# A change to a kernel

A Trainium2 kernel in raw Bass. Each change is traced through the code before it is run; then its result is given, and at the end why.

## The inputs

From the reference program:

~~~python
D_MODEL = 1024
BATCH = 1
SEQ = 256
DEPTH = 2
N_EVEN = (DEPTH + 1) // 2
N_ODD = DEPTH // 2
HEAD_DIM = 64
CONV_W = 3
A_W = D_MODEL // 2
B_W = D_MODEL - A_W
POOL_WINDOWS = (2, 4, 8, 16)
N_POOL = len(POOL_WINDOWS)
POOL_G = B_W // N_POOL
EV_IN_W = 3 * A_W + B_W
MIX_W = A_W + B_W
H_FOX = D_MODEL // (2 * HEAD_DIM)
H_MOBA = D_MODEL // (2 * HEAD_DIM)
H_ATT = H_FOX + H_MOBA
ATT_W = H_ATT * HEAD_DIM
OD_IN_W = 3 * ATT_W + H_FOX
ATTN_SCALE = HEAD_DIM ** -0.5
FOX_Q_BLOCK = 128
MOBA_BLOCK = 256
MOBA_TOPK = 3
MOBA_Q_CHUNK = 32
T5_BUCKETS = 32
T5_MAX_DIST = 128
FORGET_BIAS_INIT = 2.0
D_FF = 2816
RMS_EPS = 1e-6
GRID_W = 64
CTX_LEN = 256
N_MIXERS = 2
N_A = (DEPTH + 1) // 2
N_B = DEPTH // 2
MLA_HEADS = 8
QK_NOPE = 128
QK_ROPE = 64
V_DIM = 128
QK_DIM = QK_NOPE + QK_ROPE
Q_LORA = 384
KV_LORA = 256
ROPE_THETA = 10000.0
Q_BLOCK = 128
GM_CHUNK = 128
GM_GROUPS = 8
GM_HALF = 2 * D_MODEL
GM_GROUP_DIM = GM_HALF // GM_GROUPS
FFN_HIDDEN = 4 * D_MODEL
N_MOD = 6
def setup_inputs(seed=0):
    out = dict(first_inputs(seed))
    for name, value in second_inputs(seed + 1).items():
        if name != "x":
            out[name + "_2"] = value
    return out
def setup_inputs(seed=0):
    import zlib
    import numpy as np
    out = dict(_drawn_inputs(seed))
    spreads = {}
    factors = {'ffn_conv_b': 7.127,
     'ctx_2': 3.587,
     'norm_mix_g_2': 3.264,
     'mla_q_a_norm_2': 8.0,
     'mla_kv_a_norm_2': 8.0,
     'mla_q_norm_2': 8.0,
     'mla_k_norm_2': 8.0,
     'gm_ln_g_2': 5.544,
     'gm_ln_b_2': 24.295,
     'gm_bs_2': 5.722,
     'norm_ffn_g_2': 4.521}
    for name, (base, spread) in spreads.items():
        noise = np.random.default_rng([zlib.crc32(name.encode()), seed]).standard_normal(out[name].shape)
        drawn = base * np.exp(spread * noise) if base else spread * noise
        out[name] = jnp.asarray(drawn.astype(out[name].dtype))
    for name, factor in factors.items():
        out[name] = (out[name] * factor).astype(out[name].dtype)
    return out
~~~

## The kernel

This version passes the check below. Parts that the changes do not touch are left out, as marked.

~~~python
from contextlib import ExitStack
import concourse.bass as bass
from concourse import mybir
F32 = mybir.dt.float32
F32R = mybir.dt.float32r
ALU = mybir.AluOpType
ACT = mybir.ActivationFunctionType
AX = mybir.AxisListType
P = 128
S = 256
TT = S // P
D = 1024
KB = D // P
FF = 2816
FFB = FF // P
HID = 4096
GMH = 2048
EPS = 1e-6
SLOTS = 4
SLOT_W = 2048
HD = 64
HEADS = 16
FOX = 8
MH = 8
NOPE, ROPE, VD = 128, 64, 128
QKD = NOPE + ROPE
QL, KVL = 384, 256
# ... lines 28 to 36 left out
ROW = {}
# ... lines 38 to 43 left out
class Aff:
    def __init__(self, c, reg=None, k=0):
        self.c, self.reg, self.k = c, reg, k
    def __add__(self, n):
        return Aff(self.c + n, self.reg, self.k)
    def __sub__(self, n):
        return self + (-n)
    def __mul__(self, n):
        return Aff(self.c * n, self.reg, self.k * n)
def val(x):
    if not isinstance(x, Aff):
        return x
    return x.c if x.reg is None else x.reg * x.k + x.c
def build(nc, I, out):
    ctx = ExitStack()
    with ctx:
        def sb(name, shape, dt=F32):
            return ctx.enter_context(nc.sbuf_tensor(name, shape, dt))
        def sem(name):
            return ctx.enter_context(nc.semaphore(name))
# ... lines 64 to 70 stand in the diff
        acc = sb("acc", [P, 5, 1024])
        work = sb("work", [P, 7424])
        cst = sb("cst", [P, C_ALL])
# ... lines 74 to 79 left out
        wf = sb("wf", [P, KB, 8])
        zf = sb("zf", [P, 5, 16])
        rs = sb("rs", [P, 40])
# ... lines 83 to 89 stand in the diff
        causal = cst[:, C_MASK:C_MASK + P]
# ... lines 91 to 94 left out
        def wk(a, n):
            return work[:, a:a + n]
        hs = wk(0, 2048).rearrange("p (t d) -> p t d", t=TT)
        xf = wk(4096, 2048).rearrange("p (k t) -> p k t", k=KB)
        xn_hi3 = xn_hi[:, :].rearrange("p (k t) -> p k t", k=KB)
        xn_lo3 = xn_lo[:, :].rearrange("p (k t) -> p k t", k=KB)
# ... lines 101 to 104 left out
            return vec[:, c:c + 1]
# ... lines 106 to 111 stand in the diff
            v = kview(w)
            return lambda j: v[:, :, bass.ds(val(j * stride + c0), n)]
# ... lines 114 to 120 left out
        def add(src, kb, n, at=0):
# ... lines 122 to 130 left out
        T_POOL = len(width)
# ... lines 132 to 154 left out
        R_STEPS = HID // 256
# ... lines 156 to 172 left out
        T_QK = len(width)
# ... lines 174 to 180 left out
        T_ODO = len(width)
# ... lines 182 to 191 left out
        T_HEAD = len(width)
# ... lines 193 to 207 left out
        GM_STEPS = GMH // 256
        T_GM = add_paired(f_src(gm_w), t_src(I["gm_w_out_2"][0], 2), GM_STEPS)
        T_RELU1 = add_paired(*relu_sources(1), R_STEPS, I["ffn_w1_2"][1])
        N_TILES = len(width)
# ... lines 212 to 222 stand in the diff
        spare = width[T_HEAD]
# ... lines 224 to 226 left out
        la_qst = w_hi[s_r][:, spare + 512:spare + 768]
# ... lines 228 to 233 stand in the diff
        U_FFN1 = U_FFN0 + 16
        U_BC1 = U_FFN1 + 32
        U_RELU0 = U_BC1 + 3
        U_BC2 = U_RELU0 + 32
        U_GM = U_BC2 + 5
        U_RELU1 = U_GM + 8
        U_BC3 = U_RELU1 + 8
        stage = wk(6144, ROW_TILES * P).rearrange("p (r c) -> p r c", r=ROW_TILES)
        row_pieces, at = [], 0
        for name, n in ROWS:
            src = I[name]
            if name.endswith(("q_norm_2", "k_norm_2")):
                src = src[0:1, 0:P]
            else:
                while len(src.shape) > 1:
                    src = src.rearrange("a b -> (a b)") if len(src.shape) == 2 else src.rearrange("a b c -> (a b c)")
                src = src.rearrange("(r c) -> r c", c=P)
# ... lines 251 to 256 left out
        hi_done, lo_done, w_used = sem("hi_done"), sem("lo_done"), sem("w_used")
        side_full = [sem(f"side_full{i}") for i in range(SLOTS)]
        side_used = sem("side_used")
        in_h = [sem(f"in_h{t}") for t in range(TT)]
        part_hi, part_lo = sem("part_hi"), sem("part_lo")
        in_rows_b = sem("in_rows_b")
        first_rows = [x for x in row_pieces if x[0] == 0]
        later_rows = [x for x in row_pieces if x[0]]
        in_cst, in_rows, in_small = sem("in_cst"), sem("in_rows"), sem("in_small")
        vec_ps, vec_ready, cs_ready = sem("vec_ps"), sem("vec_ready"), sem("cs_ready")
        rb_ready, half_ready, rows_ps, rows_sb, rows_out = sem("rb_ready"), sem("half_ready"), sem("rows_ps"), sem("rows_sb"), sem("rows_out")
        bias_in, ctx_in = sem("bias_in"), sem("ctx_in")
        h_ready, sq_done, rstd_ready = sem("h_ready"), sem("sq_done"), sem("rstd_ready")
        hs_ready, xt_ps, xf_ready = sem("hs_ready"), sem("xt_ps"), sem("xf_ready")
        xn_ready = sem("xn_ready")
        fold_done, sel_ready, ada_ps, mod_ready = sem("fold_done"), sem("sel_ready"), sem("ada_ps"), sem("mod_ready")
        all_out = sem("all_out")
# ... lines 274 to 285 stand in the diff
                   "head_kv", "kqlo", "values", "a_rstd", "kn", "qpe", "kq_ps", "kq", "s_ps", "max", "exp", "p", "t_ps", "pt_a", "pt_d",
                   "o_ps", "ohi", "a_ready")
        GM = group("gm", "v", "sq", "rstd", "norm", "ws_in", "ws_ps", "ws", "bs_in", "u", "vs", "m_ps",
# ... lines 289 to 311 left out
        HEAD = {n: k for k, n in enumerate(["ev", "ffn0", "od", "ffn1", "relu0", "relu1"])}
# ... lines 313 to 329 left out
        def f_at(j, steps):
            if j < 3:
                return j
            return 2 * j - 1 if j < steps - 1 else 2 * j - 2
# ... lines 334 to 421 left out
        def _(act):
            def split(t):
                t = t if isinstance(t, Aff) else Aff(t)
                if t.c >= N_TILES:
                    return
                s, w = t.c % SLOTS, width[t.c]
                act.wait_ge(raw_full[s], val(Aff(landed[t.c], t.reg, t.k * 16 // SLOTS)))
                if t.c >= SLOTS:
                    act.wait_ge(w_used, val(t - (SLOTS - 1)))
                nc.scalar.activation(w_hi[s][:, 0:w], raw[s][:, 0:w], ACT.Copy).then_inc(hi_done, 1)
# ... lines 432 to 485 left out
            def head_copy(name, tile):
                k = HEAD[name]
                act.wait_ge(head_t, k + 1)
                nc.scalar.activation(wk(0, 512), ps[0][:, :], ACT.Copy).then_inc(head_cp, 1)
                act.wait_ge(w_used, tile + 2)
# ... lines 491 to 496 stand in the diff
                nc.scalar.activation(w_hi[t % SLOTS][:, 0:w], raw[t % SLOTS][:, 0:w], ACT.Copy).then_inc(part_hi, 1)
                nc.scalar.activation(w_hi[t % SLOTS][:, w:2 * w], raw[t % SLOTS][:, w:2 * w], ACT.Copy).then_inc(hi_done, 1)
# ... lines 499 to 588 left out
            norm("od", lambda b: col("mix_norm_g", 8 + b), late=(T_QK + 2, T_QK + 3))
# ... lines 590 to 600 stand in the diff
                if j == 3:
# ... lines 602 to 606 left out
            def at_exp(i):
                act.wait_ge(AT["max"], 2 * i + 2)
                s, c = at_sb[i % 4], 32 + 4 * (i % 4)
                src = s if i < FOX else at_bank(i)
# ... lines 611 to 760 left out
            split(T_WO + 4)
# ... lines 762 to 777 stand in the diff
                        split(f + 4)
# ... lines 779 to 791 stand in the diff
            norm("gm", lambda b: mod[:, 24 + b:25 + b], lambda b: mod[:, 16 + b:17 + b], late=(T_GMV + 2, T_GMV + 3))
            gm_v = wk(0, 4096).rearrange("p (t d) -> p t d", t=TT)
            for c in range(4):
                act.wait_ge(w_used, T_GMV + 2 * c + 2)
                for t in range(TT):
# ... lines 797 to 808 stand in the diff
                c = 512 * gm_slot(j)
                nc.scalar.activation(a_hi[:, c:c + 512], gm_t[par], ACT.Copy).then_inc(GM["ahi"], 1)
                if j < 2 or j == GM_STEPS - 1:
# ... lines 812 to 814 left out
            act.wait_ge(GM["ws"], 2)
# ... lines 816 to 848 left out
        la_kpe = acc[:, 2, 0:KT * ROPE].rearrange("p (t d) -> p t d", t=KT)
        la_rot = acc[:, 2, 256:256 + TT * ROPE].rearrange("p (t d) -> p t d", t=TT)
# ... lines 851 to 857 stand in the diff
        @block.vector
        def _(dve):
# ... lines 860 to 864 left out
            def split(t):
                t = t if isinstance(t, Aff) else Aff(t)
                if t.c >= N_TILES:
                    return
                s, w = t.c % SLOTS, width[t.c]
# ... lines 870 to 875 stand in the diff
                    c = RCOL[name] + t
                    nc.vector.tensor_scalar(hs[:, t, :], src[:, t, :], rstd[:, c:c + 1], None, ALU.mult).then_inc(hs_ready, 1)
# ... lines 878 to 917 left out
            def ada(s, slot, kb, also=None):
                s = s if isinstance(s, Aff) else Aff(s)
                tile = side[:, s.c % SLOTS, :]
                dve.wait_ge(side_full[s.c % SLOTS], val(Aff(16 * (s.c // SLOTS + 1), s.reg, s.k * 4)))
                if kb.reg is None and kb.c == 0:
                    if also is not None:
                        nc.vector.tensor_scalar(acc[:, also, :], tile, cs[:, 8:9], None, ALU.mult)
                    nc.vector.tensor_scalar(acc[:, slot, :], tile, cs[:, 0:1], None, ALU.mult).then_inc(side_used, 1)
                    return
                if also is not None:
                    nc.vector.scalar_tensor_tensor(acc[:, also, :], tile, cs[:, bass.ds(val(kb + 8), 1)], acc[:, also, :],
                                                   ALU.mult, ALU.add)
                nc.vector.scalar_tensor_tensor(acc[:, slot, :], tile, cs[:, bass.ds(val(kb), 1)], acc[:, slot, :],
                                               ALU.mult, ALU.add).then_inc(side_used, 1)
# ... lines 932 to 942 left out
            def shift_cols(dst, sums, layer, comp):
                return nc.vector.tensor_tensor(mod[:, dst:dst + 8], sums, bias_cols(layer, comp), ALU.add)
            def gain_cols(dst, sums, layer, comp, g):
                chain(shift_cols(dst, sums, layer, comp))
                return nc.vector.scalar_tensor_tensor(mod[:, dst:dst + 8], mod[:, dst:dst + 8], 1.0, g, ALU.add, ALU.mult)
# ... lines 948 to 1016 left out
                nc.vector.tensor_tensor(a_lo[:, c], ev_y, a_hi[:, c].bitcast(F32), ALU.subtract).then_inc(EV["a_ready"], 1)
# ... lines 1018 to 1045 left out
                    nc.vector.tensor_tensor(f_p, ps[bank + 1][:, :], f_s, ALU.mult).then_inc(g["prod"], 1)
# ... lines 1047 to 1049 left out
                    nc.vector.tensor_tensor(a_lo[:, c], f_p, a_hi[:, c].bitcast(F32), ALU.subtract).then_inc(g["a_ready"], 1)
# ... lines 1051 to 1100 left out
            def at_scores(i):
                dve.wait_ge(AT["s_ps"], i + 1)
                s, bank = at_sb[i % 4], at_bank(i)
                if i < FOX:
                    f = [zf[:, 4, 8 * t + i:8 * t + i + 1] for t in range(TT)]
                    nc.vector.scalar_tensor_tensor(s[:, 0:P], bank[:, 0:P], f[0], causal, ALU.add, ALU.add).then_inc(AT["s_sb"], 1)
                    nc.vector.tensor_scalar(s[:, P:2 * P], bank[:, P:2 * P], f[1], None, ALU.add).then_inc(AT["s_sb"], 1)
# ... lines 1108 to 1115 left out
            boundary("od", late=(T_QK + 2, T_QK + 3))
# ... lines 1117 to 1122 stand in the diff
                nc.vector.tensor_tensor(zf[:, 0, 8 * t:8 * t + 8], ps[7][:, 8 * t:8 * t + 8], bf[:, :], ALU.add).then_inc(AT["z"], 1)
            dve.wait_ge(AT["z"], 2)
            chain(nc.vector.tensor_scalar(zf[:, 2, :], zf[:, 0, :], 0.0, None, ALU.min))
# ... lines 1126 to 1143 stand in the diff
            dve.wait_ge(rows_out, 16)
            for i in range(4):
                at_scores(i)
            dve.wait_ge(ada_ps, 1)
# ... lines 1148 to 1152 left out
            gain_cols(24, sums[:, 8:16], 0, 1, g_mix).then_inc(mod_ready, 1)
# ... lines 1154 to 1329 left out
            boundary("relu0", acc[:, 0, :], bank0=0, late=(T_RELU0 + 2, T_RELU0 + 3))
            g_mix1 = vec[:, ROW["norm_mix_g_2"] + 8:ROW["norm_mix_g_2"] + 16]
# ... lines 1332 to 1357 stand in the diff
                    step(Aff(j), j % 2, Aff(base + j), 2 if j == 2 else 0, Aff(0) if j == 2 else None)
# ... lines 1359 to 1363 left out
                for j in range(3 if n else 9, R_STEPS):
                    step(Aff(j), j % 2, Aff(base + f_at(j, R_STEPS)), 0 if j == 14 else 1, Aff(j - 2) if j <= 9 else None)
                    if n == 0 and 9 < j < 13:
                        fold((0, 1, 3)[j - 10], wk(0, 1024), wk(1024 + 32 * (j - 10), 32), 3 if j == 12 else None)
# ... lines 1368 to 1375 stand in the diff
                for t in range(TT):
                    dve.wait_ge(GM["v"], 2 * c + t + 1)
                    at = 40 + 24 * t + 6 * c
                    nc.vector.bn_stats(st[:, at:at + 6], gm_v[:, t, 512 * c:512 * c + 512]).then_inc(GM["sq"], 1)
# ... lines 1380 to 1382 left out
            dve.wait_ge(GM["ws_ps"], 1)
            for c in range(2):
                nc.vector.tensor_copy(gm_wst[:, 512 * c:512 * c + 512], ps[6 + c][:, :]).then_inc(GM["ws"], 1)
# ... lines 1386 to 1395 left out
            def gm_norm(q):
                vv = [gm_v[:, t, 512 * q:512 * q + 512] for t in range(TT)]
                units = [U_BC2 + 1 + 2 * (q // 2) + m for m in range(2)]
# ... lines 1399 to 1403 left out
                if q % 2:
                    last.then_inc(side_used, 1)
                    dve.wait_ge(side_used, units[0] + 1)
# ... lines 1407 to 1410 left out
                if q % 2:
                    last.then_inc(side_used, 1)
                    dve.wait_ge(side_used, units[1] + 1)
# ... lines 1414 to 1416 left out
            def gm_slice(j):
# ... lines 1418 to 1423 stand in the diff
                    .then_inc(GM["t"], 1)
                if j + 1 < GM_STEPS:
                    gm_slice(j + 1)
                if 2 <= j < GM_STEPS - 1:
# ... lines 1428 to 1434 stand in the diff
                if j == GM_STEPS - 1:
                    fold(0, acc[:, 1, :], wk(6656, 32), 4)
                if j < 2 or j == GM_STEPS - 1:
                    split(f + 4)
                if 3 <= j < 6:
                    for kb in range(3 * j - 9, min(3 * j - 6, KB)):
                        if kb:
                            dve.wait_ge(side_used, U_GM + kb)
# ... lines 1443 to 1453 stand in the diff
            gm_step(2)
# ... lines 1455 to 1459 left out
            def relu1_mods():
                dve.wait_ge(ada_ps, 7)
                gain_cols(40, ps[3][:, 0:8], 1, 4, g_ffn1).then_inc(mod_ready, 1)
# ... lines 1463 to 1468 left out
        def _(pe):
            def parts(s, c, n):
                return w_hi[s][:, c:c + n], w_lo[s][:, c:c + n]
            def f_tile(t, bank, fresh=None, mid=None):
                t = t if isinstance(t, Aff) else Aff(t)
                pe.wait_ge(lo_done, val(t + 1))
                for b in range(2):
                    o = ps[bank][:, b * S:b * S + S]
                    if b and mid is not None:
                        mid()
                    for k in range(KB):
                        if fresh is not None and b == 0 and k % 2 == 0:
                            pe.wait_ge(xn_ready, XN[fresh] + k // 2 + 1)
                        hi, lo = parts(t.c % SLOTS, k * 256 + b * P, P)
# ... lines 1483 to 1488 stand in the diff
                pe.wait_ge(lo_done, val(t + 1))
                cuts = [(c, min(512, n - c)) for c in range(0, n, 512)]
                for m, k in enumerate(blocks):
                    for tt in range(TT):
                        xh, xl = (y[:, k, tt * P:tt * P + P] for y in x)
                        begin, end = first and m == 0, last and m == len(blocks) - 1
# ... lines 1495 to 1504 left out
            def t_half(tiles, tt, bank, n, x, fresh=None, mid=None, free=True):
                for i, (t, blocks) in enumerate(tiles):
                    if tt == 0:
                        pe.wait_ge(lo_done, t + 1)
                    for m, k in enumerate(blocks):
                        if mid is not None and mid[0] == (i, m):
                            mid[1]()
                        if fresh is not None and k % 2 == 0:
                            pe.wait_ge(xn_ready, XN[fresh] + 4 * tt + k // 2 + 1)
                        xh, xl = (y[:, k, tt * P:tt * P + P] for y in x)
                        hi, lo = parts(t % SLOTS, m * n, n)
                        o = ps[bank][:, 0:n]
                        nc.tensor.matmul(o, xh, hi, start=i == 0 and m == 0, stop=False)
                        nc.tensor.matmul(o, xh, lo, start=False, stop=False)
                        last = nc.tensor.matmul(o, xl, hi, start=False, stop=i == len(tiles) - 1 and m == len(blocks) - 1)
                    if tt == 1 and free:
                        last.then_inc(w_used, 1)
                return last
# ... lines 1523 to 1555 left out
            def transposes(name, t):
                for c in range(2):
                    pe.wait_ge(hs_ready, HS[name] + 2 * t + c + 1)
                    for m in range(4):
                        b = 4 * c + m
                        last = nc.tensor.transpose(ps[bank_of(name, t, c)][:, m * P:m * P + P], hs[:, t, b * P:b * P + P], ident)
                    last.then_inc(xt_ps, 1)
# ... lines 1563 to 1596 left out
            def head_out(name):
                for tt in range(TT):
                    pe.wait_ge(head_cp, 2 * HEAD[name] + tt + 1)
                    for i in range(2):
                        for b in range(2):
                            c = 512 * tt + 256 * i + P * b
                            last = nc.tensor.transpose(ps[2 + i][:, b * S + tt * P:b * S + tt * P + P], wk(c, P), ident)
                last.then_inc(head_ps, 1)
            def fold_out(red, bank, c0=0):
                parts4 = red.rearrange("p (b m) -> p m b", m=4)
                n = parts4.shape[2]
                for m in range(4):
                    last = nc.tensor.matmul(ps[bank][32 * m:32 * m + 32, c0:c0 + n], sel, parts4[:, m, :], start=True, stop=True)
                return last
# ... lines 1611 to 1660 left out
            def gated(n, base, after):
# ... lines 1662 to 1690 left out
                pe.wait_ge(g["a_ready"], G_STEPS - 2)
                t_tile(base + 4 * G_STEPS - 6, (0, 1), False, False)
                if n == 1:
                    pe.wait_ge(g["prod"], G_STEPS)
                    norm("ctx")
                def ready(i):
                    pe.wait_ge(g["a_ready"], G_STEPS - 1 + i)
                t_tail([(base + 4 * G_STEPS - 5, (2, 3)), (base + 4 * G_STEPS - 4, (4, 5))], False, ready, after)
# ... lines 1699 to 1709 stand in the diff
                            last = nc.tensor.matmul(ps[7][:, 8 * t:8 * t + 8], xf[:, k, t * P:t * P + P], wf[:, k, :],
                                                    start=k == 0, stop=k == KB - 1)
# ... lines 1712 to 1721 left out
            def at_scores(i):
# ... lines 1723 to 1735 left out
                qk = [(at_bank(n), at_qk[HD * (n % 2):HD * (n % 2) + HD, n // 2, :], at_qk[HD * (n % 2):HD * (n % 2) + HD, 8 + n // 2, :])
# ... lines 1737 to 1758 left out
            def out_piece(tile, tt, blocks, begin=False, free=False):
                for m, k in blocks:
                    xh, xl = (y[:, k, tt * P:tt * P + P] for y in (a_hi3, a_lo3))
                    for x_part, w_part in ((xh, 0), (xh, 1), (xl, 0)):
                        for c in range(2):
                            w = parts(tile % SLOTS, m * D + 512 * c, 512)[w_part]
                            last = nc.tensor.matmul(ps[2 * tt + c][:, :], x_part, w,
# ... lines 1766 to 1776 stand in the diff
                if j == 1:
                    pe.wait_ge(sel_ready, 1)
                    pe.wait_ge(fold_done, 1)
                    pe.wait_ge(AT["s_sb"], 12)
                    fold_out(od_red, 3, 384).then_inc(ada_ps, 1)
            for i in range(0, HEADS, 2):
# ... lines 1783 to 1786 left out
                if i + 4 < HEADS:
# ... lines 1788 to 1796 stand in the diff
                at_sums(i)
            pe.wait_ge(lo_done, T_ODO + 2)
            out_piece(T_ODO + 1, 0, ((0, 2), (1, 3)))
            out_piece(T_ODO + 1, 1, ((0, 2), (1, 3)), free=True)
            def od_ready(i):
# ... lines 1802 to 1808 stand in the diff
                pe.wait_ge(LA["kscaled"], KT)
                for b in range(2):
                    for t in range(KT):
# ... lines 1812 to 1826 stand in the diff
            cqt = [y[:, 1024:1792].rearrange("p (k t) -> p k t", k=3) for y in (xn_hi, xn_lo)]
            def la_project(i, x, nk, tiles, base, n, where, fresh=None):
                for m in tiles:
                    for k in range(nk):
                        if fresh is not None and m == 0:
                            pe.wait_ge(LA["l_ready"], fresh + k)
                        hi, lo = parts((T_HEAD + i) % SLOTS, base + k * n, n)
# ... lines 1834 to 1938 left out
            def la_ready(i):
# ... lines 1940 to 1950 stand in the diff
                        w = base + 3
                    elif j.reg is None and j.c == R_STEPS - 3:
                        w = base + 2 * R_STEPS - 3
                    else:
                        w = j * 2 + (base + 2)
# ... lines 1956 to 1962 stand in the diff
# ... lines 1963 to 1966 left out
# ... lines 1967 to 1980 stand in the diff
            relu(0, T_RELU0, "gm")
            for c in range(4):
                if c == 2:
# ... lines 1984 to 1990 stand in the diff
                    for g in range(8):
                        last = nc.tensor.transpose(ps[6 + g // 4][:, (g % 4) * P:(g % 4) * P + P], gm_ws[:, g * P:g * P + P], ident)
# ... lines 1993 to 2000 stand in the diff
                    pe.wait_ge(GM["t"], j - 1)
# ... lines 2002 to 2006 left out
                last.then_inc(GM["m_ps"], 1)
            def gm_t_step(j):
                pe.wait_ge(GM["a_ready"], j + 1)
# ... lines 2010 to 2019 stand in the diff
            for j in range(3, 7):
                gm_u(j)
# ... lines 2022 to 2027 left out
            def gm_ready(i):
                pe.wait_ge(GM["a_ready"], GM_STEPS - 1 + i)
            def gm_columns():
                pe.wait_ge(fold_done, 4)
# ... lines 2032 to 2221 left out
~~~

## The check

Each version is built for the chip and then run in the instruction-level simulator with its race detector on. The run must end, and the outputs must be finite and agree with the reference within bounds. A version can fail by a data race, a semaphore race, a deadlock, NaN or inf, wrong values, a read of memory that it has not written, or a refusal by the build. The simulator fills memory that was never written with NaN and refuses most reads of bytes that still belong to an earlier tile.

## Change 1, to the kernel above

~~~diff
--- before.py
+++ after.py
@@ -64,7 +64,9 @@
         raw = [sb(f"raw{i}", [P, SLOT_W]) for i in range(SLOTS)]
         w_hi = [sb(f"w_hi{i}", [P, SLOT_W], F32R) for i in range(SLOTS)]
         w_lo = [sb(f"w_lo{i}", [P, SLOT_W], F32R) for i in range(SLOTS)]
-        xn_hi, xn_lo = sb("xn_hi", [P, KB * S], F32R), sb("xn_lo", [P, KB * S], F32R)
+        xn = sb("xn", [P, 2 * KB * S], F32R)
+        xn_hi, xn_lo = xn[:, 0:KB * S], xn[:, KB * S:]
+        xn_both = xn[:, :].rearrange("p (c k t) -> p k c t", c=2, k=KB)
         a_hi, a_lo = sb("a_hi", [P, KB * S], F32R), sb("a_lo", [P, KB * S], F32R)
         h = sb("h", [P, TT, D])
         side = sb("side", [P, SLOTS, 1024])
@@ -83,7 +85,8 @@
         rstd = sb("rstd", [P, 40])
         half = sb("half", [P, 8])
         rel = sb("rel", [33, 8])
-        ps = [ctx.enter_context(nc.psum_tensor(f"ps{i}", [P, 512], F32)) for i in range(8)]
+        banks = ctx.enter_context(nc.psum_tensor("ps", [P, 8 * 512], F32))
+        ps = [banks[:, 512 * i:512 * i + 512] for i in range(8)]
         ident = cst[:, C_ID:C_ID + P]
         tri_ones = cst[:, C_U:C_U + 2 * P]
         ones = cst[:, C_U + P:C_U + 2 * P]
@@ -106,6 +109,11 @@
         def vcol(name, n):
             return vec[:, bass.ds(val(n + ROW[name]), 1)]
         scratch = nc.dram_tensor("bias_rows", (8, 512), F32, kind="Internal").ap()
+        def wide(bank):
+            v = banks[:, 512 * bank:512 * bank + 1024].rearrange("p (b c t) -> p b c t", b=2, c=2)
+            return v[:, :, 0, :], v[:, :, 1, :]
+        def pair(x):
+            return x.rearrange("p (b t) -> p b t", b=2)
         def kview(w):
             return w.rearrange("(k p) n -> p k n", p=P)
         def f_src(w, c0=0, stride=256, n=256):
@@ -212,11 +220,11 @@
         at_sb = [wk(6144, 384), wk(6528, 384), acc[:, 4, 0:384], acc[:, 4, 384:768]]
         at_pt = [wk(6912, 384), acc[:, 3, 640:1024]]
         def at_bank(i):
-            return ps[(i + 2) % 4]
+            return ps[i % 4]
         def at_out_bank(i):
             return ps[4 + i // 2 % 2]
         def at_pt_bank(i):
-            return ps[i if i < 2 else 6 + i % 2]
+            return ps[2 + i if i < 2 else 6 + i % 2]
         gate_row = a_hi[:, 1024:1408]
         pick = a_lo[:, 1024:2048].rearrange("p (h q) -> p h q", h=FOX)
         s_k, s_r = (T_HEAD + 3) % SLOTS, (T_HEAD + 2) % SLOTS
@@ -228,6 +236,11 @@
         la_red = wk(3072, 64)
         od_red = wk(6912, 128)
         GM_BANK = [0, 2, 6, 4]
+        GM_WIDE = 6
+        J_QK, J_RELU0 = 0, 6
+        J_GM = J_RELU0 + R_STEPS - 2
+        J_RELU1 = J_GM + GM_WIDE
+        at_low, relu_low, gm_low = wk(5120, 512), wk(6656, 512), acc[:, 3, 512:1024]
         LOOP0, LOOP1 = 2, 8
         TRIPS = (LOOP1 - LOOP0) // 2
         U_FFN0 = 0
@@ -274,12 +287,13 @@
         q_done = sem("q_done")
         head_t, head_cp, head_ps = sem("head_t"), sem("head_cp"), sem("head_ps")
         dve_step, pool_step = sem("dve_step"), sem("pool_step")
+        low_out, join_done = sem("low_out"), sem("join_done")
         def group(prefix, *names):
             return {n: sem(f"{prefix}_{n}") for n in names}
         EV = group("ev", "gate", "prod", "tap2", "tap1", "conv", "y", "yhi", "a_ready", "pin", "pool", "phi",
                    "pool_ready", "pool_a", "ybf", "ybhi")
         FFN = [group(f"ffn{n}", "a0", "tap", "conv", "silu", "prod", "ahi", "a_ready") for n in range(2)]
-        RELU = [group(f"relu{n}", "relu", "sq", "ahi", "a_ready") for n in range(2)]
+        RELU = [group(f"relu{n}", "sq", "ahi", "a_ready") for n in range(2)]
         AT = group("at", "qk", "v_sb", "v_act", "z_ps", "z", "nabs", "ez", "ln", "neg", "f_ps", "f", "sel", "s_ps", "s_sb",
                    "max", "exp", "p", "t_ps", "pt", "o_ps", "ohi", "a_ready")
         LA = group("la", "kv_sb", "q_sb", "ksq", "qsq", "psq", "krstd", "qrstd", "kscaled", "qscaled", "lt_ps", "lxf", "l_ready", "a_ps", "a_sq",
@@ -491,6 +505,8 @@
                 nc.scalar.activation(wk(512, 512), ps[1][:, :], ACT.Copy).then_inc(head_cp, 1)
             def ev_gain(b):
                 return col("mix_norm_g", b)
+            def low_copy(dst, bank):
+                nc.scalar.activation(pair(dst), wide(bank)[1], ACT.Copy).then_inc(low_out, 1)
             def split_parts(t):
                 act.wait_ge(raw_full[t % SLOTS], landed[t])
                 w = width[t] // 2
@@ -590,11 +606,17 @@
             head_copy("od", T_QK)
             act.wait_ge(head_ps, HEAD["od"] + 1)
             for j in range(8):
-                if j >= 2:
+                if j < 2:
+                    nc.scalar.activation(wk(512 * j, 512), ps[2 + j][:, :], ACT.Copy, scale=HD ** -0.5).then_inc(AT["qk"], 1)
+                else:
                     act.wait_ge(w_used, T_QK + j + 1)
-                nc.scalar.activation(wk(512 * j, 512), ps[(j - 2) % 4][:, :], ACT.Copy, scale=HD ** -0.5 if j < 4 else 1.0)\
-                    .then_inc(AT["qk"], 1)
+                    if j > 2:
+                        act.wait_ge(join_done, J_QK + j - 2)
+                    low_copy(at_low, 2 * (j % 2))
                 split(T_QK + j + 4)
+                if 2 <= j < 4:
+                    act.wait_ge(join_done, J_QK + j - 1)
+                    nc.scalar.activation(wk(512 * j, 512), wk(512 * j, 512), ACT.Copy, scale=HD ** -0.5).then_inc(AT["qk"], 1)
                 if j == 2:
                     act.wait_ge(sel_ready, 1)
                     nc.scalar.activation(pick, sel[:, 0:FOX].unsqueeze(2).to_broadcast([P, FOX, P]), ACT.Copy).then_inc(AT["sel"], 1)
@@ -762,16 +784,21 @@
             split(T_WO + 5)
             r_r, r_s = wk(6144, 512), [wk(2048 + 512 * m, 512) for m in range(2)]
             def relu(n, base):
-                g = RELU[n]
-                def step(j, par, f, bank, more):
+                g, joins = RELU[n], J_RELU1 if n else J_RELU0
+                def step(j, par, f, more):
                     if j.c < 2:
                         act.wait_ge(head_ps, HEAD[f"relu{n}"] + 1)
+                        src = ps[2 + j.c][:, :]
                     else:
                         act.wait_ge(w_used, val(f + 1))
-                    nc.scalar.activation(r_r, ps[bank][:, :], ACT.Relu).then_inc(g["relu"], 1)
-                    if j.c >= 2:
+                        low_copy(relu_low, 2 * par)
                         split(f + 4)
-                    act.wait_ge(g["sq"], val(j + 1))
+                        act.wait_ge(join_done, val(j + (joins - 1)))
+                        src = r_r
+                    nc.scalar.activation(r_r, src, ACT.Relu).then_inc(g["sq"], 1)
+                    act.wait_ge(g["sq"], val(j * 2 + 1))
+                    nc.scalar.activation(r_s[par], r_r, ACT.Square).then_inc(g["sq"], 1)
+                    act.wait_ge(g["sq"], val(j * 2 + 2))
                     c = 512 * a_slot(j, par)
                     nc.scalar.activation(a_hi[:, c:c + 512], r_s[par], ACT.Copy).then_inc(g["ahi"], 1)
                     if j.c < 2:
@@ -779,13 +806,13 @@
                     for m in range(more):
                         split(f + 5 + m)
                 for j in range(3):
-                    step(Aff(j), j % 2, Aff(base + j), (2, 3, 0)[j], 2 if j == 2 else 0)
+                    step(Aff(j), j % 2, Aff(base + j), 2 if j == 2 else 0)
                 with act.Fori(0, 5) as i:
                     for m in range(2):
                         j = Aff(3 + m, i, 2)
-                        step(j, 1 - m, j * 2 + (base - 1), 1 - m, 1)
+                        step(j, 1 - m, j * 2 + (base - 1), 1)
                 for j in range(13, R_STEPS):
-                    step(Aff(j), j % 2, Aff(base + f_at(j, R_STEPS)), j % 2, (1, 0, 1)[j - 13])
+                    step(Aff(j), j % 2, Aff(base + f_at(j, R_STEPS)), (1, 0, 1)[j - 13])
             norm("relu0", lambda b: mod[:, 40 + b:41 + b], lambda b: mod[:, 32 + b:33 + b], late=(T_RELU0 + 2, T_RELU0 + 3))
             head_copy("relu0", T_RELU0)
             relu(0, T_RELU0)
@@ -797,12 +824,17 @@
                     nc.scalar.activation(gm_v[:, t, 512 * c:512 * c + 512], ps[GM_BANK[c] + t][:, :], ACT.Gelu).then_inc(GM["v"], 1)
                 split(T_GMV + 2 * c + 4)
                 split(T_GMV + 2 * c + 5)
-            gm_u = wk(6144, 512)
+            gm_u = [wk(6144 + 512 * m, 512) for m in range(2)]
             gm_t = [acc[:, 4, 512 * m:512 * m + 512] for m in range(2)]
             def gm_step(j):
                 f, par = T_GM + f_at(j, GM_STEPS), j % 2
-                act.wait_ge(w_used, f + 1)
-                nc.scalar.activation(gm_u, ps[par][:, :], ACT.Gelu).then_inc(GM["u"], 1)
+                if j < GM_WIDE:
+                    act.wait_ge(w_used, f + 1)
+                    low_copy(gm_low, 6 if j == 1 else 0)
+                    act.wait_ge(join_done, J_GM + j + 1)
+                else:
+                    act.wait_ge(w_used, f + 1)
+                nc.scalar.activation(gm_u[par], gm_u[par] if j < GM_WIDE else ps[par][:, :], ACT.Gelu).then_inc(GM["u"], 1)
                 if 2 <= j < GM_STEPS - 1:
                     split(f + 4)
                 act.wait_ge(GM["prod"], j + 1)
@@ -851,7 +883,7 @@
         r_r, r_s = wk(6144, 512), [wk(2048 + 512 * m, 512) for m in range(2)]
         gm_v = wk(0, 4096).rearrange("p (t d) -> p t d", t=TT)
         gm_bs, gm_wst, gm_ws = wk(4096, 1024), wk(5120, 1024), wk(6144, 1024)
-        gm_u = wk(6144, 512)
+        gm_u = [wk(6144 + 512 * m, 512) for m in range(2)]
         gm_t = [acc[:, 4, 512 * m:512 * m + 512] for m in range(2)]
         gm_vs = acc[:, 3, 0:512].rearrange("p (t c) -> p t c", t=TT)
         SEG = [(0, P), (P, 3 * P)]
@@ -870,6 +902,9 @@
                 dve.wait_ge(hi_done, val(t + 1))
                 nc.vector.tensor_tensor(w_lo[s][:, 0:w], raw[s][:, 0:w], w_hi[s][:, 0:w].bitcast(F32), ALU.subtract)\
                     .then_inc(lo_done, 1)
+            def join(dst, bank, low, count):
+                dve.wait_ge(low_out, val(count))
+                nc.vector.tensor_tensor(pair(dst), wide(bank)[0], pair(low), ALU.add).then_inc(join_done, 1)
             def scale(name, src):
                 for t in range(TT):
                     dve.wait_ge(rstd_ready, 2 * RSTD[name] + t + 1)
@@ -1117,6 +1152,9 @@
             nc.vector.tensor_reduce(sel, ident.rearrange("p (g r) -> p r g", g=4), AX.X, ALU.add).then_inc(sel_ready, 1)
             split(T_QK + 4)
             split(T_QK + 5)
+            def at_join(j):
+                join(wk(512 * j, 512), 2 * (j % 2), at_low, J_QK + j - 1)
+            at_join(2)
             dve.wait_ge(in_small, 16 * 5)
             dve.wait_ge(AT["z_ps"], 1)
             for t in range(TT):
@@ -1126,18 +1164,23 @@
             nc.vector.scalar_tensor_tensor(zf[:, 1, :], zf[:, 2, :], 2.0, zf[:, 0, :], ALU.mult, ALU.subtract).then_inc(AT["nabs"], 1)
             fold(0, wk(4096, 1024), od_red[:, 0:32])
             split(T_QK + 6)
+            at_join(3)
             fold(1, wk(4096, 1024), od_red[:, 32:64])
             split(T_QK + 7)
+            at_join(4)
             dve.wait_ge(AT["ln"], 1)
             nc.vector.tensor_tensor(zf[:, 3, :], zf[:, 1, :], zf[:, 2, :], ALU.subtract).then_inc(AT["neg"], 1)
             chain(nc.vector.memset(gate_row.bitcast(F32), 0.0))
+            at_join(5)
             dve.wait_ge(AT["f_ps"], 1)
             nc.vector.tensor_scalar(zf[:, 4, :], ps[6][:, 0:16], -1.0, None, ALU.mult)
             at_gate_rows()
             split(T_QK + 8)
             fold(2, wk(4096, 1024), od_red[:, 64:96])
+            at_join(6)
             split(T_QK + 9)
             fold(3, wk(4096, 1024), od_red[:, 96:128], 1)
+            at_join(7)
             for j in range(6, 8):
                 split(T_QK + j + 4)
             dve.wait_ge(AT["f"], 1)
@@ -1332,26 +1375,25 @@
             g_ffn1 = vec[:, ROW["norm_ffn_g_2"] + 8:ROW["norm_ffn_g_2"] + 16]
             def relu0_mods():
                 dve.wait_ge(ada_ps, 6)
-                shift_cols(16, ps[3][:, 0:8], 1, 0)
-                shift_cols(32, ps[3][:, 16:24], 1, 3)
-                gain_cols(24, ps[3][:, 8:16], 1, 1, g_mix1).then_inc(mod_ready, 1)
+                shift_cols(16, ps[0][:, 0:8], 1, 0)
+                shift_cols(32, ps[0][:, 16:24], 1, 3)
+                gain_cols(24, ps[0][:, 8:16], 1, 1, g_mix1).then_inc(mod_ready, 1)
             def relu(n, base):
-                g = RELU[n]
+                g, joins = RELU[n], J_RELU1 if n else J_RELU0
                 def step(j, par, f, more, kb=None):
-                    dve.wait_ge(g["relu"], val(j + 1))
-                    nc.vector.tensor_tensor(r_s[par], r_r, r_r, ALU.mult).then_inc(g["sq"], 1)
                     if j.c >= 2:
-                        split(f + 4)
+                        join(r_r, 2 * par, relu_low, j + (joins - 1))
+                    units = []
+                    if kb is not None:
+                        units = [(kb * 4 + (U_RELU0 + c), c) for c in range(4)] if n == 0 else [(kb + U_RELU1, 1)]
+                    for unit, slot in units[:2]:
+                        ada(unit, slot, kb)
                     dve.wait_ge(g["ahi"], val(j + 1))
                     c = slice(a_slot(j, par) * 512, a_slot(j, par) * 512 + 512)
                     nc.vector.tensor_tensor(a_lo[:, c], r_s[par], a_hi[:, c].bitcast(F32), ALU.subtract).then_inc(g["a_ready"], 1)
-                    if j.c < 2:
-                        split(f + 4)
-                    if kb is not None and n == 0:
-                        for c in range(4):
-                            ada(kb * 4 + (U_RELU0 + c), c, kb)
-                    if kb is not None and n == 1:
-                        ada(kb + U_RELU1, 1, kb)
+                    split(f + 4)
+                    for unit, slot in units[2:]:
+                        ada(unit, slot, kb)
                     for m in range(more):
                         split(f + 5 + m)
                 for j in range(3):
@@ -1368,8 +1410,8 @@
                     if j == 13:
                         dve.wait_ge(ada_ps, 8 if n else 5)
                         gate_rows(1 if n else 2, (2, 3), U_BC3 if n else U_BC2)
-                    if n == 0 and j == 14:
-                        relu0_mods()
+                if n == 0:
+                    relu0_mods()
             relu(0, T_RELU0)
             boundary("gm", acc[:, 4, :], late=(T_GMV + 2, T_GMV + 3))
             def gm_stats(c):
@@ -1418,6 +1460,8 @@
                 return nc.vector.tensor_copy(gm_vs, gm_v[:, :, j * 256:j * 256 + 256]).then_inc(GM["vs"], 1)
             def gm_step(j):
                 f, par = T_GM + f_at(j, GM_STEPS), j % 2
+                if 2 <= j < GM_WIDE:
+                    gm_join(j)
                 dve.wait_ge(GM["m_ps"], j + 1)
                 nc.vector.tensor_tensor(gm_t[par].rearrange("p (b q) -> p b q", b=4), ps[2 + par][:, :].rearrange("p (b q) -> p b q", b=4),
                                         gm_bs[:, j * P:j * P + P].unsqueeze(1).to_broadcast([P, 4, P]), ALU.add)\
@@ -1428,7 +1472,7 @@
                     split(f + 4)
                 dve.wait_ge(GM["t"], j + 1)
                 dve.wait_ge(GM["u"], j + 1)
-                nc.vector.tensor_tensor(gm_t[par], gm_t[par], gm_u, ALU.mult).then_inc(GM["prod"], 1)
+                nc.vector.tensor_tensor(gm_t[par], gm_t[par], gm_u[par], ALU.mult).then_inc(GM["prod"], 1)
                 dve.wait_ge(GM["ahi"], j + 1)
                 c = slice(512 * gm_slot(j), 512 * gm_slot(j) + 512)
                 nc.vector.tensor_tensor(a_lo[:, c], gm_t[par], a_hi[:, c].bitcast(F32), ALU.subtract).then_inc(GM["a_ready"], 1)
@@ -1443,11 +1487,15 @@
                         ada(U_GM + kb, 0, Aff(kb))
                 for m in range(gm_more(j)):
                     split(f + 5 + m)
+            def gm_join(j):
+                join(gm_u[j % 2], 6 if j == 1 else 0, gm_low, J_GM + j + 1)
             gm_slice(0)
             split(T_GM + 2)
+            gm_join(0)
             split(T_GM + 3)
             dve.wait_ge(GM["bs_in"], 16)
             gm_step(0)
+            gm_join(1)
             gm_norm(1)
             gm_step(1)
             gm_norm(2)
@@ -1483,6 +1531,18 @@
                         nc.tensor.matmul(o, hi, xn_hi3[:, k, :], start=k == 0, stop=False)
                         nc.tensor.matmul(o, hi, xn_lo3[:, k, :], start=False, stop=False)
                         last = nc.tensor.matmul(o, lo, xn_hi3[:, k, :], start=False, stop=k == KB - 1)
+                last.then_inc(w_used, 1)
+            def f_wide(t, bank, mid=None):
+                t = t if isinstance(t, Aff) else Aff(t)
+                pe.wait_ge(lo_done, val(t + 1))
+                for b in range(2):
+                    o = ps[bank + b]
+                    if b and mid is not None:
+                        mid()
+                    for k in range(KB):
+                        hi, lo = parts(t.c % SLOTS, k * 256 + b * P, P)
+                        nc.tensor.matmul(o[:, :].rearrange("p (c t) -> p c t", c=2), hi, xn_both[:, k], start=k == 0, stop=False)
+                        last = nc.tensor.matmul(o[:, 0:S], lo, xn_hi3[:, k, :], start=False, stop=k == KB - 1)
                 last.then_inc(w_used, 1)
             def t_tile(t, blocks, first, last, x=(a_hi3, a_lo3), free=True, bank0=4, n=D, done=None):
                 t = t if isinstance(t, Aff) else Aff(t)
@@ -1699,11 +1759,13 @@
             gated(0, T_FFN0, "od")
             head("od", T_QK)
             for j in range(2, 8):
-                if j < 4:
-                    pe.wait_ge(head_cp, 2 * HEAD["od"] + j - 1)
+                if j == 2:
+                    pe.wait_ge(head_cp, 2 * HEAD["od"] + 1)
+                elif j == 3:
+                    pe.wait_ge(AT["qk"], 2)
                 else:
-                    pe.wait_ge(AT["qk"], j - 3)
-                f_tile(T_QK + j, (j - 2) % 4, mid=(lambda: head_out("od")) if j == 2 else None)
+                    pe.wait_ge(join_done, J_QK + j - 3)
+                f_wide(T_QK + j, 2 * (j % 2), mid=(lambda: head_out("od")) if j == 2 else None)
                 if j == 2:
                     for t in range(TT):
                         for k in range(KB):
@@ -1766,11 +1828,12 @@
                                                     start=begin and m == 0 and x_part is xh and w_part == 0, stop=False)
                 if free:
                     last.then_inc(w_used, 1)
-            pe.wait_ge(AT["qk"], 6)
+            pe.wait_ge(AT["qk"], 4)
+            pe.wait_ge(join_done, J_QK + 5)
             pe.wait_ge(AT["f"], 1)
             pe.wait_ge(AT["sel"], 1)
             at_scores(0)
-            pe.wait_ge(AT["qk"], 8)
+            pe.wait_ge(join_done, J_QK + 6)
             at_scores(2)
             for j in range(4):
                 t_tile(T_V + j, (2 * j, 2 * j + 1), j == 0, j == 3, x=(xn_hi3, xn_lo3))
@@ -1788,9 +1851,9 @@
                     at_scores(i + 4)
                 elif i == 12:
                     pe.wait_ge(lo_done, T_ODO + 1)
-                    out_piece(T_ODO, 1, ((0, 0), (1, 1)), begin=True)
+                    out_piece(T_ODO, 0, ((0, 0), (1, 1)), begin=True)
                 else:
-                    out_piece(T_ODO, 0, ((0, 0), (1, 1)), begin=True, free=True)
+                    out_piece(T_ODO, 1, ((0, 0), (1, 1)), begin=True, free=True)
                 if i == 0:
                     pe.wait_ge(AT["v_sb"], 2)
                     pe.wait_ge(AT["v_act"], 2)
@@ -1802,7 +1865,7 @@
                 pe.wait_ge(AT["a_ready"], HEADS // 2)
             t_tail([(T_ODO + 2, (4, 5)), (T_ODO + 3, (6, 7))], False, od_ready, "ffn1", bank0=0)
             gated(1, T_FFN1, None)
-            xn = (xn_hi3, xn_lo3)
+            xn_parts = (xn_hi3, xn_lo3)
             kv_tiles = [(T_LA, range(4)), (T_LA + 1, range(4, 8))]
             q_tiles = [(T_LA + 2, range(4)), (T_LA + 3, range(4, 8))]
             def latent_kv():
@@ -1812,15 +1875,15 @@
                         last = nc.tensor.transpose(ps[4 + b][:, t * P:t * P + P], kva[:, t, b * P:b * P + P], ident)
                 last.then_inc(LA["lt_ps"], 1)
             pe.wait_ge(xn_ready, XN["ctx"] + 4)
-            t_half(kv_tiles, 0, 0, KVL + ROPE, xn, mid=((1, 2), lambda: transposes("lat", 0))).then_inc(LA["a_ps"], 1)
-            t_half(kv_tiles, 1, 1, KVL + ROPE, xn, free=False).then_inc(LA["a_ps"], 1)
+            t_half(kv_tiles, 0, 0, KVL + ROPE, xn_parts, mid=((1, 2), lambda: transposes("lat", 0))).then_inc(LA["a_ps"], 1)
+            t_half(kv_tiles, 1, 1, KVL + ROPE, xn_parts, free=False).then_inc(LA["a_ps"], 1)
             pe.wait_ge(fold_done, 2)
             fold_out(la_red, 3).then_inc(ada_ps, 1)
-            t_half(kv_tiles, 0, 7, KVL + ROPE, xn, "lat", ((1, 1), lambda: transposes("lat", 1))).then_inc(LA["a_ps"], 1)
+            t_half(kv_tiles, 0, 7, KVL + ROPE, xn_parts, "lat", ((1, 1), lambda: transposes("lat", 1))).then_inc(LA["a_ps"], 1)
             pe.wait_ge(LA["kv_sb"], 2)
-            t_half(q_tiles, 0, 1, QL, xn).then_inc(LA["a_ps"], 1)
-            t_half(kv_tiles, 1, 0, KVL + ROPE, xn, "lat")
-            t_half(q_tiles, 1, 2, QL, xn, mid=((1, 2), latent_kv))
+            t_half(q_tiles, 0, 1, QL, xn_parts).then_inc(LA["a_ps"], 1)
+            t_half(kv_tiles, 1, 0, KVL + ROPE, xn_parts, "lat")
+            t_half(q_tiles, 1, 2, QL, xn_parts, mid=((1, 2), latent_kv))
             pe.wait_ge(LA["lxf"], 2)
             rows(0, (4, 5)).then_inc(ada_ps, 1)
             ckv = [y[:, 0:1024].rearrange("p (k t) -> p k t", k=2) for y in (xn_hi, xn_lo)]
@@ -1940,11 +2003,11 @@
                 pe.wait_ge(LA["a_ready"], MH - 1 + i)
             t_tail([(T_WO + 2, (4, 5)), (T_WO + 3, (6, 7))], False, la_ready, "relu0", bank0=0)
             def relu(n, base, after):
-                g = RELU[n]
+                g, joins = RELU[n], J_RELU1 if n else J_RELU0
                 name = f"relu{n}"
                 def f_step(j, par):
-                    pe.wait_ge(g["relu"], val(j - 1))
-                    f_tile(j * 2 + (base - 1) if j.reg is not None else base + f_at(j.c, R_STEPS), par)
+                    pe.wait_ge(g["sq"], val(j * 2 - 3))
+                    f_wide(j * 2 + (base - 1) if j.reg is not None else base + f_at(j.c, R_STEPS), 2 * par)
                 def t_step(j, slot, first=False):
                     pe.wait_ge(g["a_ready"], val(j + 1))
                     if j.reg is None and j.c == 0:
@@ -1956,7 +2019,7 @@
                     t_tile(w, (2 * slot, 2 * slot + 1), first, False)
                 head(name, base)
                 pe.wait_ge(head_cp, 2 * HEAD[name] + 1)
-                f_tile(base + 2, 0, mid=lambda: head_out(name))
+                f_wide(base + 2, 0, mid=lambda: head_out(name))
                 t_step(Aff(0), 2, first=True)
                 t_step(Aff(1), 1)
                 with pe.Fori(0, 5) as i:
@@ -1967,14 +2030,16 @@
                 f_step(Aff(13), 1)
                 t_step(Aff(12), 0)
                 pe.wait_ge(side_used, U_BC3 if n else U_BC2)
+                pe.wait_ge(join_done, joins + 12)
                 rows(1 if n else 2, (2, 3)).then_inc(ada_ps, 1)
                 f_step(Aff(14), 0)
-                if n == 0:
-                    pe.wait_ge(side_used, U_BC2 + 1)
-                    pe.wait_ge(fold_done, 3)
-                    fold_out(wk(1024, 96), 3).then_inc(ada_ps, 1)
+                pe.wait_ge(side_used, (U_BC3 if n else U_BC2) + 1)
                 f_step(Aff(15), 1)
                 t_step(Aff(13), 1)
+                if n == 0:
+                    pe.wait_ge(fold_done, 3)
+                    pe.wait_ge(join_done, joins + 13)
+                    fold_out(wk(1024, 96), 0).then_inc(ada_ps, 1)
                 def ready(i):
                     pe.wait_ge(g["a_ready"], R_STEPS - 1 + i)
                 t_tail([(base + 2 * R_STEPS - 2, (0, 1)), (base + 2 * R_STEPS - 1, (4, 5))], False, ready, after)
@@ -1984,7 +2049,7 @@
                     pe.wait_ge(GM["ws"], 2)
                 tiles = [(T_GMV + 2 * c + m, range(4 * m, 4 * m + 4)) for m in range(2)]
                 for tt in range(TT):
-                    t_half(tiles, tt, GM_BANK[c] + tt, 512, xn, "gm" if c == 0 else None,
+                    t_half(tiles, tt, GM_BANK[c] + tt, 512, xn_parts, "gm" if c == 0 else None,
                            ((1, 2), lambda: transposes("gm", 1)) if c == 0 and tt == 0 else None)
                 if c == 0:
                     pe.wait_ge(GM["ws_in"], 16)
@@ -1993,8 +2058,11 @@
                     last.then_inc(GM["ws_ps"], 1)
             def gm_u(j):
                 if j >= 2:
-                    pe.wait_ge(GM["u"], j - 1)
-                f_tile(T_GM + f_at(j, GM_STEPS), j % 2)
+                    pe.wait_ge(join_done, J_GM + (1 if j == 2 else min(j, GM_WIDE)))
+                if j < GM_WIDE:
+                    f_wide(T_GM + f_at(j, GM_STEPS), 6 if j == 1 else 0)
+                else:
+                    f_tile(T_GM + f_at(j, GM_STEPS), j % 2)
             def gm_mix(j):
                 pe.wait_ge(GM["vs"], j + 1)
                 if j >= 2:
@@ -2010,10 +2078,12 @@
                 t_tile(T_GM + t_at(j, GM_STEPS), (2 * gm_slot(j), 2 * gm_slot(j) + 1), j == 0, False)
             pe.wait_ge(GM["v"], 4)
             gm_u(0)
+            pe.wait_ge(GM["v"], 6)
             gm_u(1)
             gm_mix(0)
             gm_u(2)
             gm_mix(1)
+            pe.wait_ge(join_done, J_GM + 2)
             gm_t_step(0)
             gm_mix(2)
             gm_t_step(1)
~~~

### Trace

1. The diff, in order.
- `xn_hi`/`xn_lo` become halves of one `xn` tensor, with the view `xn_both`.
- Eight PSUM tensors become `banks`, and `ps[i]` are its slices; `wide` and `pair` are views.
- `at_bank` rotates by two banks, and `at_pt_bank` moves by two banks for i < 2.
- New constants `J_*` and `GM_WIDE`; staging buffers `at_low` = work 5120..5631, `relu_low` = work 6656..7167, `gm_low` = acc slot 3, columns 512..1023.
- Semaphores `low_out` and `join_done` are added; the two `relu` semaphores go.
- ACT: the q/k loop, relu and gm use `low_copy`, and Square moves to ACT.
- DVE: `join`, `at_join`, `gm_join`; `relu0_mods` moves and reads `ps[0]`.
- PE: `f_wide` into bank pairs, new waits, `out_piece` order, `fold_out` to bank 0, the name `xn_parts`.

2. Shapes. `xn` is 4096 columns, as before in total. `xn_both[:, k]` is [128, 2, 256] with step 2048 between the parts. The moving size is 512 and the output is one whole bank, the limit the Trainium skill's PSUM page gives. Semaphores: two out, two in. `xn_hi[:, :]` and `ps[bank][:, :]` still index on slices.

3. Arithmetic of `f_wide`. Columns 0..255 get hi·x_hi plus lo·x_hi, and 256..511 get hi·x_lo. The first matmul with `start=k == 0` covers all 512 columns, so the lo matmul with `start=False` adds. The right half never gets a stop of its own; the left half's last matmul, in the same bank, has one. `low_copy` takes the c=1 half of two banks and `join` adds it to the c=0 half. The DVE has one PSUM input. The three-term sum is kept.

4. Bank pairs in the q/k loop. j=2 writes banks 0 and 1: bank 0 after `head_cp` first half, bank 1 after `mid` runs `head_out`, which waits for both halves. j=3 writes banks 2 and 3 after `AT["qk"] >= 2`, the reads of `ps[2]` and `ps[3]`. j=4 waits `join_done >= 1`, the join of j=2; j=7 waits 4, the join of j=5. ACT's low copy precedes each join through `low_out`. The banks close.

5. Who else uses the bytes of `at_low`? `at_low` is `wk(5120, 512)`. The printed line `xf = wk(4096, 2048).rearrange("p (k t) -> p k t", k=KB)` covers 4096..6143, with 256 columns per k. So k=4 is 5120..5375 and k=5 is 5376..5631: exactly `at_low`.

6. When is `xf` last read? On PE, after `f_wide(T_QK + 2, 0, ...)`, the block `if j == 2:` runs for t in 0..1 and k in 0..7 `matmul(ps[7][:, 8 * t:8 * t + 8], xf[:, k, t * P:t * P + P], wf[:, k, :]`. Those reads follow the matmul that carries `last.then_inc(w_used, 1)`. For tile T_QK+2 this brings `w_used` to T_QK+3.

7. What does ACT wait for before writing? At j=2: `act.wait_ge(w_used, T_QK + j + 1)`, that is T_QK+3. The `if j > 2` wait is skipped. Then `low_copy(at_low, 0)` writes 5120..5631. The wait is met when the last matmul of `f_wide` completes, with all 16 z matmuls still behind it on PE. Could `head_ps` close it? It is raised by `head_out`, in the middle of the same `f_wide`, before the z matmuls. Could `AT["z_ps"]`? It is awaited on DVE (`dve.wait_ge(AT["z_ps"], 1)`), after `at_join(2)`, and no printed ACT line before this copy awaits it. The ACT iterations j=0 and j=1 wait for nothing newer than the head, apart from their splits, and the tiles those split (T_QK+4 and T_QK+5) need only `w_used` up to T_QK+2 (t-3). Nothing orders the write against the PE reads of xf k=4 and k=5.

8. Did the old code write there? It wrote `wk(512 * j, 512)` for j up to 7, ending at 4095, just below `xf`. The DVE `fold(0, wk(4096, 1024), ...)`, which does reuse xf's bytes, stands after the `z_ps` wait. The overlap is therefore new, and the engines are unsynchronized without a semaphore.

9. Attention rotation. Scores 0..3 now use banks 0..3, and the pt banks for i=0,1 are 2 and 3, the banks of scores 2 and 3, as in the old pairing. `fold_out(od_red, 3, 384)` waits `AT["s_sb"] >= 12`. Bank 3 is next written by pt 1 instead of score 5; whether DVE's reads of the sums come before that depends on omitted lines for `p` and is left open. At i=12 `out_piece` for tt=0 takes banks 0 and 1, those of scores 12 and 13; tt=1 follows at i=14 with the `free`. Consistent.

10. Relu counts. 14 joins per relu: first at joins+1 for j=2, last joins+14, so J_GM = 6+14 = 20 and J_RELU1 = 26. `f_step(j)` waits `sq >= 2j-3`. For j=3 that is 3, the Relu of step 1, which has read `ps[3]`; for j=8 it is 13, the Relu of step 6, which follows join 6; for j=15 it is 27, step 13. `rows` into banks 2 and 3 waits joins+12, the join of step 13. `fold_out` into bank 0 waits joins+13, step 14. `r_r` is rewritten by join j only after `low_out` j, which ACT issues after its step j-1 has waited for Square. These close.

11. Gm. Join 0 uses bank 0, join 1 bank 6, the rest bank 0. `gm_u(2)` waits J_GM+1, the join of j=0; `gm_u(3)` waits J_GM+3, the join of j=2, and `gm_u(6)` J_GM+6. `gm_t_step(0)`, which may write banks 4 to 7, waits for J_GM+2, so bank 6 is free. ACT waits join j before its next `low_copy`, so `gm_low` is safe.

12. Weighing. The wait cycles printed all resolve, and no read of unwritten bytes appears. The certain fault is step 7: ACT writes work 5120..5631 under the PE's z matmuls, with no semaphore between. It comes in the odd-layer q/k projection, before relu and gm. The race detector should report it before any wrong gate value reaches an output. The open bank 3 question ranks below it and would be the same kind of failure.

Verdict before the run: it fails with a data race (chance of passing: 5 in 100).

### Result

The version failed with a data race.

~~~text
RaceCondition: Single-core race (core 0)
WRITE(work) without proper synchronization with prior op READ(work) which is PE instruction #1882, but this WRITE is only synchronized with PE instructions through #1877.
Prior Instruction I-5987 :  PE Matmult out=[dt.float32@ps_set+3584:[[4096, 128], [1, 8]]] in=[dt.float32@wf_set+32:[[64, 128], [1, 8]], dt.float32@work_set+5120:[[7424, 128], [1, 128]]] start_tensor_calc=False stop_tensor_calc=False tile_size=(128, 128) tile_position=(0, 0) 
Current Instruction I-944 : ACT Activation wait:S[w_used]>=57 out=[dt.float32@work_set+5120:[[7424, 128], [1, 512]]] in=[dt.float32@ps_set+256:[[4096, 128], [512, 2], [1, 256]], 0, 1, 0] func=ActivationFunctionType.Copy  update:S[low_out]++1
~~~

## Trying a fix

Step 7 found this fault. ACT's `low_copy(at_low, 0)` at j=2 writes work 5120..6143's first 512 columns. PE #1882 is a z matmul reading `xf` from 5120, while `w_used` >= 57 covers PE only through #1877. ACT must wait for `AT["z_ps"]`.

~~~diff
--- before.py
+++ after.py
@@ -613,4 +613,6 @@
                     if j > 2:
                         act.wait_ge(join_done, J_QK + j - 2)
+                    else:
+                        act.wait_ge(AT["z_ps"], 1)
                     low_copy(at_low, 2 * (j % 2))
                 split(T_QK + j + 4)
~~~

DVE reads both z results after `AT["z_ps"]` reaches 1, so that count likely marks the last `xf` read. The printed z matmuls need nothing from this ACT copy, so the wait should close no cycle. Later copies follow it on ACT. The remaining risk is a second fault the race hid: bank 3 between the folded sums and the probability transpose, or a left-out user of `relu_low` or `gm_low`. Chance of passing: 66 in 100.

The patched version failed with a data race.

~~~text
RaceCondition: Single-core race (core 0)
READ(acc) without proper synchronization with prior op WRITE(acc) which is DVE instruction #1123, but this READ is only synchronized with DVE instructions through #1122.
Prior Instruction I-4284 : DVE TensorScalarPtr wait:S[side_full0]>=400 out=[dt.float32@acc_set+1024:[[5120, 128], [1, 1024]]] in=[dt.float32@side_set:[[4096, 128], [1, 1024]], dt.float32@cs_set:[[16, 128], [1, 1]]] op0=AluOpType.mult reverse0=False op1=AluOpType.bypass reverse1=False apply_transpose=False is_tensor_scalar_addr=False is_scalar_tensor_tensor=False is_tensor_tensor_scan=False negate_second_output=False  update:S[side_used]++1
[cut]
~~~

### A second try, on top of the first

The first fault is gone and a fault it hid now shows. `side_full0` >= 400 gives unit 96, `U_RELU1`: DVE #1123 is the second relu's kb=0 `ada` at j=2, writing slot 1. The reader's line is cut; it is likely kb=1's `ada` at j=3, on DVE. The change put `ada` ahead of the `ahi` wait. What precedes it now is `low_out` for j=3, by which ACT has awaited only join 2, which is #1122, directly before the write. The old `ahi` wait covered a DVE product issued after the previous `ada`. The first relu is safe likely because `side_full` recycles each unit four later, on the same slot. The second needs its own count: `U_RELU1 + kb` increments, as `U_GM + kb` does in gm. Waiting keeps the new order.

~~~diff
--- before.py
+++ after.py
@@ -1389,4 +1389,6 @@
                     if kb is not None:
                         units = [(kb * 4 + (U_RELU0 + c), c) for c in range(4)] if n == 0 else [(kb + U_RELU1, 1)]
+                    if n == 1 and kb is not None:
+                        dve.wait_ge(side_used, val(kb + U_RELU1))
                     for unit, slot in units[:2]:
                         ada(unit, slot, kb)
~~~

Before kb the count asks for every unit through the previous one, so each accumulation sees its predecessor finished. For kb=0 it asks for 96, all units issued earlier on DVE; kb=7 asks for 103. Those increments come from earlier DVE work, so no cycle arises. The same slip covered kb=1 to 7, and one line mends all. A later hidden race in the second relu's tail remains possible. Chance of passing: 80 in 100.

The patched version passed the check.

The run confirms both waits: neither race shows, and the outputs agree; it was not run on a chip. The patch cures them. It orders a little more than the races need: `AT["z_ps"]` also covers the last z matmuls, on k=6 and k=7, whose columns `at_low` does not touch, and the wait before kb=0 stands ahead of a step that starts the sum and reads no `acc`. It gives up ACT's first low copy overlapping the z matmuls. The line that raises `AT["z_ps"]` is left out, so the first try inferred its place; the pass bears that out. The reader's line in the second message is cut, so the second try inferred that too; the pass bears it out, since the wait it added stands only before the second relu's `ada` steps. The kb=1 to 7 waits were not tested one by one.

## Why change 1 failed

The deciding rule, that engines run independently unless a semaphore orders them, is on the Trainium skill's architecture page. Before the change no printed ACT copy in this loop went past column 4095 of `work`, so none of them had to wait for the reads of `xf`. On a chip ACT could overwrite `xf` under the PE and spoil the forget-gate logits; not run.

The second fault falls under another rule: a VectorE instruction that reads what an earlier one on the same engine wrote needs a semaphore wait or an explicit drain too. The Trainium skill's VectorE page says that the pipeline flush does not make this safe, though in its measured cases one intervening VectorE instruction did. Here others stand between the two `ada` steps, so the run shows a missing order, not a wrong sum on a chip.

The trace in hindsight. The forecast was right, by the right cause: steps 5 to 7 decided it and hold. Step 9 left the bank 3 question open on omitted lines; the patched version keeps that bank mapping and passes, which settles it for the check. Step 1 did not list the move of `ada` ahead of the `ahi` wait, step 10 did not examine it, and the first try's forecast of a hidden second fault looked at bank 3 and the staging buffers instead. Moving an accumulation ahead of a wait should have prompted the question of what else orders it after its predecessor. In the second relu nothing did until the last patch.

To carry over. When a change adds a staging buffer at a hand-chosen offset, intersect its columns with every live view of the same tensor, and check that the writer's wait comes after the last reader, not after an earlier increment on that reader's queue. When it moves an instruction ahead of a wait, check which dependences that wait was carrying, those within one engine included.
